# Parity-split layout for the high/low float32r operands and the value weights, with matching access patterns for matmuls, norms and attention keys

A Trainium2 kernel in Tile, reviewed for correctness before it was run.

## The reference

~~~python
import math
import jax
import jax.numpy as jnp
from jax import lax
import numpy as np
D_MODEL = 2048
BATCH = 1
SEQ = 256
DEPTH = 2
DIFF_HEADS = 8
DIFF_HEAD_DIM = 64
DIFF_WIDTH = DIFF_HEADS * 2 * DIFF_HEAD_DIM
PARTIAL_ROPE_DIM = DIFF_HEAD_DIM // 4
MLA_HEADS = 8
MLA_Q_RANK = 512
MLA_KV_RANK = 256
MLA_NOPE_DIM = 128
MLA_ROPE_DIM = 64
MLA_V_DIM = 128
MLA_WIDTH = MLA_HEADS * MLA_V_DIM
IN_SIZES = (DIFF_WIDTH, DIFF_WIDTH, DIFF_WIDTH, MLA_Q_RANK, MLA_KV_RANK, MLA_ROPE_DIM, D_MODEL, D_MODEL)
IN_COLS = 3 * DIFF_WIDTH + MLA_Q_RANK + MLA_KV_RANK + MLA_ROPE_DIM + 2 * D_MODEL
D_FF = -((-8 * D_MODEL) // (3 * 256)) * 256
PLE_DIM = 256
ROPE_THETA = 500000.0
Q_BLOCK = 128
NORM_EPS = 1e-6
SUBLN_EPS = 1e-5
kernel_name = 'hybrid_diffattn_mla_gated_encoder'
def rmsnorm(x, g, eps=NORM_EPS):
    xf = x.astype(jnp.float32)
    y = xf * lax.rsqrt(jnp.mean(xf * xf, axis=-1, keepdims=True) + eps)
    return (y * g.astype(jnp.float32)).astype(x.dtype)
def rope_tables(positions, dim):
    inv_freq = ROPE_THETA ** (-jnp.arange(0, dim, 2, dtype=jnp.float32) / dim)
    ang = positions.astype(jnp.float32)[..., None] * inv_freq
    return jnp.cos(ang), jnp.sin(ang)
def apply_rope(x, cos, sin):
    x1, x2 = jnp.split(x.astype(jnp.float32), 2, axis=-1)
    c = cos[:, :, None, :]
    s = sin[:, :, None, :]
    return jnp.concatenate([x1 * c - x2 * s, x2 * c + x1 * s], axis=-1).astype(x.dtype)
def apply_partial_rope(x, cos, sin):
    return jnp.concatenate([apply_rope(x[..., :PARTIAL_ROPE_DIM], cos, sin), x[..., PARTIAL_ROPE_DIM:]], axis=-1)
def to_blocks(t):
    b, s = t.shape[:2]
    return jnp.swapaxes(t.reshape((b, s // Q_BLOCK, Q_BLOCK) + t.shape[2:]), 0, 1)
def from_blocks(t):
    t = jnp.swapaxes(t, 0, 1)
    return t.reshape((t.shape[0], t.shape[1] * t.shape[2]) + t.shape[3:])
def diff_attention(q, k, v, lam):
    b, s = q.shape[:2]
    qh = q.reshape(b, s, DIFF_HEADS, 2, DIFF_HEAD_DIM)
    kh = k.reshape(b, s, DIFF_HEADS, 2, DIFF_HEAD_DIM)
    scale = DIFF_HEAD_DIM ** -0.5
    def one_block(qb):
        scores = jnp.einsum('bqhcd,bkhcd->bhcqk', qb, kh).astype(jnp.float32) * scale
        probs = jax.nn.softmax(scores, axis=-1)
        weights = probs[:, :, 0] - lam * probs[:, :, 1]
        return jnp.einsum('bhqk,bkhe->bqhe', weights.astype(v.dtype), v)
    return from_blocks(lax.map(one_block, to_blocks(qh)))
def latent_attention(q_nope, q_rope, k_nope, k_rope, v):
    scale = (MLA_NOPE_DIM + MLA_ROPE_DIM) ** -0.5
    def one_block(qs):
        qn, qr = qs
        scores = (jnp.einsum('bqhd,bkhd->bhqk', qn, k_nope).astype(jnp.float32)
                  + jnp.einsum('bqhr,bkr->bhqk', qr, k_rope).astype(jnp.float32)) * scale
        probs = jax.nn.softmax(scores, axis=-1)
        return jnp.einsum('bhqk,bkhd->bqhd', probs.astype(v.dtype), v)
    return from_blocks(lax.map(one_block, (to_blocks(q_nope), to_blocks(q_rope))))
def setup_inputs(seed: int = 0) -> dict:
    key = jax.random.key(seed)
    ks = iter(jax.random.split(key, 32))
    f32 = jnp.float32
    def w(shape, fan_in):
        return jax.random.normal(next(ks), shape, f32) * (fan_in ** -0.5)
    def gain(shape):
        return 1.0 + 0.02 * jax.random.normal(next(ks), shape, f32)
    x = jax.random.normal(next(ks), (BATCH, SEQ, D_MODEL), f32)
    p = jax.random.normal(next(ks), (DEPTH, BATCH, SEQ, PLE_DIM), f32)
    offsets = jax.random.randint(next(ks), (BATCH, 1), 0, SEQ, dtype=jnp.int32)
    positions = jnp.arange(SEQ, dtype=jnp.int32)[None, :] + offsets
    return {
        'x': x,
        'p': p,
        'positions': positions,
        'g_mix': gain((DEPTH, D_MODEL)),
        'w_in': w((DEPTH, D_MODEL, IN_COLS), D_MODEL),
        'lambda_q1': 0.1 * jax.random.normal(next(ks), (DEPTH, DIFF_HEAD_DIM), f32),
        'lambda_k1': 0.1 * jax.random.normal(next(ks), (DEPTH, DIFF_HEAD_DIM), f32),
        'lambda_q2': 0.1 * jax.random.normal(next(ks), (DEPTH, DIFF_HEAD_DIM), f32),
        'lambda_k2': 0.1 * jax.random.normal(next(ks), (DEPTH, DIFF_HEAD_DIM), f32),
        'g_subln': gain((DEPTH, 2 * DIFF_HEAD_DIM)),
        'g_q_latent': gain((DEPTH, MLA_Q_RANK)),
        'w_q_up': w((DEPTH, MLA_Q_RANK, MLA_HEADS * (MLA_NOPE_DIM + MLA_ROPE_DIM)), MLA_Q_RANK),
        'g_kv_latent': gain((DEPTH, MLA_KV_RANK)),
        'w_kv_up': w((DEPTH, MLA_KV_RANK, MLA_HEADS * (MLA_NOPE_DIM + MLA_V_DIM)), MLA_KV_RANK),
        'w_branch_diff': w((DEPTH, DIFF_WIDTH, D_MODEL), DIFF_WIDTH),
        'w_branch_mla': w((DEPTH, MLA_WIDTH, D_MODEL), MLA_WIDTH),
        'w_out': w((DEPTH, D_MODEL, D_MODEL), D_MODEL),
        'g_ffn': gain((DEPTH, D_MODEL)),
        'w_gate_up': w((DEPTH, D_MODEL, 2 * D_FF), D_MODEL),
        'w_down': w((DEPTH, D_FF, D_MODEL), D_FF),
        'w_ple_in': w((DEPTH, PLE_DIM, D_MODEL), PLE_DIM),
        'g_ple': gain((DEPTH, D_MODEL)),
        'w_ple_gate': w((DEPTH, D_MODEL, D_MODEL), D_MODEL),
        'g_final': gain((D_MODEL,)),
    }
def reference(x, p, positions, g_mix, w_in, lambda_q1, lambda_k1, lambda_q2, lambda_k2, g_subln,
              g_q_latent, w_q_up, g_kv_latent, w_kv_up, w_branch_diff, w_branch_mla, w_out,
              g_ffn, w_gate_up, w_down, w_ple_in, g_ple, w_ple_gate, g_final):
    f32 = jnp.float32
    b, s, _ = x.shape
    cos_p, sin_p = rope_tables(positions, PARTIAL_ROPE_DIM)
    cos_m, sin_m = rope_tables(positions, MLA_ROPE_DIM)
    split_at = [int(c) for c in np.cumsum(IN_SIZES)[:-1]]
    for i in range(DEPTH):
        lam_init = 0.8 - 0.6 * math.exp(-0.3 * i)
        h = rmsnorm(x, g_mix[i])
        z = h @ w_in[i]
        dq, dk, dv, cq, ckv, kr, ga, gb = jnp.split(z, split_at, axis=-1)
        dq = apply_partial_rope(dq.reshape(b, s, 2 * DIFF_HEADS, DIFF_HEAD_DIM), cos_p, sin_p)
        dk = apply_partial_rope(dk.reshape(b, s, 2 * DIFF_HEADS, DIFF_HEAD_DIM), cos_p, sin_p)
        dv = dv.reshape(b, s, DIFF_HEADS, 2 * DIFF_HEAD_DIM)
        lam = (jnp.exp(jnp.sum(lambda_q1[i].astype(f32) * lambda_k1[i].astype(f32)))
               - jnp.exp(jnp.sum(lambda_q2[i].astype(f32) * lambda_k2[i].astype(f32))) + lam_init)
        od = diff_attention(dq, dk, dv, lam)
        od = rmsnorm(od, g_subln[i], SUBLN_EPS) * (1.0 - lam_init)
        y_diff = od.reshape(b, s, DIFF_WIDTH) @ w_branch_diff[i]
        qf = (rmsnorm(cq, g_q_latent[i]) @ w_q_up[i]).reshape(b, s, MLA_HEADS, MLA_NOPE_DIM + MLA_ROPE_DIM)
        q_nope = qf[..., :MLA_NOPE_DIM]
        q_rope = apply_rope(qf[..., MLA_NOPE_DIM:], cos_m, sin_m)
        kvf = (rmsnorm(ckv, g_kv_latent[i]) @ w_kv_up[i]).reshape(b, s, MLA_HEADS, MLA_NOPE_DIM + MLA_V_DIM)
        k_nope = kvf[..., :MLA_NOPE_DIM]
        v_mla = kvf[..., MLA_NOPE_DIM:]
        k_rope = apply_rope(kr[:, :, None, :], cos_m, sin_m)[:, :, 0, :]
        om = latent_attention(q_nope, q_rope, k_nope, k_rope, v_mla)
        y_mla = om.reshape(b, s, MLA_WIDTH) @ w_branch_mla[i]
        merged = jax.nn.sigmoid(ga) * y_diff + jax.nn.sigmoid(gb) * y_mla
        x = x + merged @ w_out[i]
        gu = rmsnorm(x, g_ffn[i]) @ w_gate_up[i]
        gate, up = jnp.split(gu, 2, axis=-1)
        x = x + (jax.nn.silu(gate) * up) @ w_down[i]
        e = p[i] @ w_ple_in[i]
        x = x + jax.nn.sigmoid(rmsnorm(x, g_ple[i]) @ w_ple_gate[i]) * e
    return rmsnorm(x, g_final)
_drawn_inputs = setup_inputs
def setup_inputs(seed=0):
    import zlib
    import numpy as np
    out = dict(_drawn_inputs(seed))
    spreads = {}
    factors = {'g_mix': 3.196,
     'g_subln': 5.048,
     'g_q_latent': 8.0,
     'g_kv_latent': 8.0,
     'g_ffn': 3.364,
     'g_ple': 153.422,
     'g_final': 23.891}
    for name, (base, spread) in spreads.items():
        noise = np.random.default_rng([zlib.crc32(name.encode()), seed]).standard_normal(out[name].shape)
        drawn = base * np.exp(spread * noise) if base else spread * noise
        out[name] = jnp.asarray(drawn.astype(out[name].dtype))
    for name, factor in factors.items():
        out[name] = (out[name] * factor).astype(out[name].dtype)
    return out
~~~

## The kernel before

This version passed the check below.

~~~python
import itertools
import math
from contextlib import ExitStack
import numpy as np
import concourse.bass as bass
import concourse.tile as tile
from concourse import mybir
from concourse._compat import with_exitstack
from concourse.masks import make_identity
F32 = mybir.dt.float32
F32R = mybir.dt.float32r
I32 = mybir.dt.int32
AF = mybir.ActivationFunctionType
ALU = mybir.AluOpType
AX = mybir.AxisListType
P = 128
T = 256
DM = 2048
NC = DM // P
DEPTH = 2
DH = 8
MH = 8
QR = 512
KVR = 256
DFF = 5632
NF = DFF // P
PLE = 256
THETA = 500000.0
EPS = 1e-6
SUB_EPS = 1e-5
MLA_SCALE = (128 + 64) ** -0.5
FF_PARTS = ((0, 14), (14, 28), (28, 44))
PT = 8
W_BUFS = 4
WARM = 8
BOTH = 4
PAD = 96
STEP = 48
NO_SYNC = mybir.DependencyInfo(mybir.DependencyClass.NoSync, mybir.DependencyReason.DATA)
TWO_PI = 2.0 * math.pi
C1 = 6.28125
C2 = float(np.float32(math.floor((TWO_PI - C1) * 2.0**20) / 2.0**20))
C3 = float(np.float32(TWO_PI - C1 - C2))
ROUND = 12582912.0
PI_IN = float(np.nextafter(np.float32(math.pi), np.float32(0)))
@with_exitstack
def encoder(ctx, tc, x, p, positions, cols, lams, wq, wk, wv, wcq, wckv, wkr, wga, wgb,
            w_q_up, w_kn, w_v, w_bd, w_bm, w_out, w_gate, w_up, w_down, w_pin, w_pg, rope_c, out):
    nc = tc.nc
    V, A, PE = nc.vector, nc.scalar, nc.tensor
    PSUM = bass.MemoryType.PSUM
    pool = lambda name, bufs=1, **k: ctx.enter_context(tc.tile_pool(name=name, bufs=bufs, **k))
    const = pool("const")
    wts = pool("wts")
    tmp = pool("tmp")
    stat = pool("stat")
    ps_mm = pool("ps_mm", 4, space=PSUM)
    ps_s = pool("ps_s", 2, space=PSUM)
    ps_at = pool("ps_at", 2, space=PSUM)
    def scratch(tag, bufs, n=T):
        return tmp.tile([P, n], F32, tag=tag, name=tag, bufs=bufs)
    def bank(ps=ps_at, tag="at", name="at", shape=(P, 2 * T)):
        return ps.tile(list(shape), F32, tag=tag, name=name)
    def tt(o, a, b, op):
        return V.tensor_tensor(out=o, in0=a, in1=b, op=op)
    def stt(o, a, s, b, op0, op1):
        return V.scalar_tensor_tensor(out=o, in0=a, scalar=s, in1=b, op0=op0, op1=op1)
    def ts(o, a, s1, s2, op0, op1=ALU.bypass):
        return V.tensor_scalar(out=o, in0=a, scalar1=s1, scalar2=s2, op0=op0, op1=op1)
    ua = [const.tile([P, 2 * T], F32R, name=f"ua{j}") for j in range(NC)]
    ub = [const.tile([P, 2 * T], F32R, name=f"ub{j}") for j in range(NC)]
    def slot(name):
        return lambda j, dt=F32: const.tile([P, 2, T], dt, tag=f"{name}{j}", name=f"{name}{j}")
    fa, fb, fc = slot("fa"), slot("fb"), slot("fc")
    def operand(t):
        return t.rearrange("p c t -> p (c t)")
    xT = const.tile([P, NC, T], F32, name="xT")
    gcol = const.tile([P, cols.shape[1] + PAD], F32, name="gcol")[:, : cols.shape[1]]
    rc = const.tile([P, rope_c.shape[1]], F32, name="rc")
    nc.scalar.dma_start(gcol, cols)
    off = {}
    at = 0
    for name, n in COLS:
        off[name] = at
        at += n
    def g(name, i=0):
        return gcol[:, off[name] + i : off[name] + i + 1]
    ident = const.tile([P, P], F32, name="ident")
    make_identity(nc, ident)
    ones = const.tile([P, P], F32, name="ones")
    V.memset(ones, 1.0)
    swap = rc[:, 4 : 4 + P]
    aside = [fa(j) for j in range(5)]
    posi = aside[0][:, 0, :].bitcast(I32)
    posf = aside[0][:, 1, :]
    def tables():
        V.tensor_copy(posf, posi)
        got = []
        for i, name in enumerate("pm"):
            ang, k, r, a = (aside[j + i][:, m, :] for j in (1, 3) for m in range(2))
            ts(ang, posf, rc[:, 2 * i : 2 * i + 1], None, ALU.mult)
            ts(k, ang, 1.0 / TWO_PI, ROUND, ALU.mult, ALU.add)
            ts(k, k, ROUND, None, ALU.subtract)
            stt(r, k, -C1, ang, ALU.mult, ALU.add)
            stt(r, k, -C2, r, ALU.mult, ALU.add)
            stt(r, k, -C3, r, ALU.mult, ALU.add)
            ts(r, r, PI_IN, -PI_IN, ALU.min, ALU.max)
            stt(a, r, -1.0, r, ALU.mult, ALU.min)
            ts(a, a, math.pi / 2, None, ALU.add)
            cs = const.tile([P, T], F32, name="cos_" + name)
            sn = const.tile([P, T], F32, name="sin_" + name)
            A.activation(cs, a, AF.Sin)
            A.activation(sn, r, AF.Sin)
            ts(sn, sn, rc[:, 2 * i + 1 : 2 * i + 2], None, ALU.mult)
            got += [cs, sn]
        return got
    neg_lam = const.tile([P, DEPTH], F32, name="neg_lam")
    gsub = const.tile([P, DEPTH], F32, name="gsub")
    lam_s = const.tile([P, DEPTH, 2], F32, name="lam_s")
    lam_in = tmp.tile([P, 2, T], F32, tag="E", name="lam_in", bufs=2).rearrange("p l (f d) -> p l f d", f=4)
    def small_loads():
        for o, i in (
            (rc, rope_c),
            (posi, positions.to_broadcast([P, T])),
            (lam_in, lams.to_broadcast([P, DEPTH * 256]).rearrange("p (l f d) -> p l f d", l=DEPTH, f=4)),
        ):
            tc.keep_in_program_order(nc.sync.dma_start(o, i))
    def lambdas():
        prs = fb(2)
        for i in range(DEPTH):
            lam_init = 0.8 - 0.6 * math.exp(-0.3 * i)
            pr = prs[:, i, :128].rearrange("p (f d) -> p f d", f=2)
            tt(pr, lam_in[:, i, 0:2, :], lam_in[:, i, 2:4, :], ALU.mult)
            V.tensor_reduce(out=lam_s[:, i, :], in_=pr, axis=AX.X, op=ALU.add)
            A.activation(lam_s[:, i, :], lam_s[:, i, :], AF.Exp)
            tt(neg_lam[:, i : i + 1], lam_s[:, i, 1:2], lam_s[:, i, 0:1], ALU.subtract)
            ts(neg_lam[:, i : i + 1], neg_lam[:, i : i + 1], -lam_init, None, ALU.add)
            ts(gsub[:, i : i + 1], g("g_subln", i), 1.0 - lam_init, None, ALU.mult)
    def piece(src, n):
        w = wts.tile([P, PT * P], F32, tag="w32", name="w32", bufs=W_BUFS)
        lo = wts.tile([P, PT * P], F32R, tag="wlo", name="wlo", bufs=3)
        if not step:
            step.append(wts.tile([P, STEP], F32, tag="step", name="step", bufs=1))
            nc.gpsimd.memset(step[0], 0.0)
        hi = wts.tile([P, PT * P], F32R, tag="whi", name="whi", bufs=3)
        m = n * P
        dst = w[:, :m]
        if len(src.shape) == 3:
            dst = dst.rearrange("p (a b) -> p a b", a=src.shape[1])
        nc.sync.dma_start(dst, src)
        last_split[:] = A.activation(hi[:, :m], w[:, :m], AF.Copy), tt(lo[:, :m], w[:, :m], hi[:, :m].bitcast(F32), ALU.subtract)
        if chores:
            with after_splits():
                chores.pop(0)()
        return hi, lo
    def squared(c):
        for j in range(c // 2, c // 2 + 2):
            sq0.append(fb(j))
            A.activation(sq0[j], xT[:, 2 * j : 2 * j + 2, :], AF.Square)
            if j:
                tt(sq0[0], sq0[0], sq0[j], ALU.add)
    last_split, last_mm, chores, sq0, step = [], [], [], [], []
    def after_splits():
        stack = ExitStack()
        for i in last_split:
            stack.enter_context(tc.issue_after(i.ins))
        return stack
    def emit(acc, hi, lo, at, us, first, last, whole):
        for j, u in enumerate(us):
            s, start, stop = slice((at + j) * P, (at + j + 1) * P), first and j == 0, last and j == len(us) - 1
            if whole:
                PE.matmul(acc[:, :T], hi[:, s], u[:, :T], start=start, stop=False)
                PE.matmul(acc[:, :T], hi[:, s], u[:, T:], start=False, stop=False)
                PE.matmul(acc[:, :T], lo[:, s], u[:, :T], start=False, stop=stop)
            else:
                PE.matmul(acc, hi[:, s], u, start=start, stop=False)
                PE.matmul(acc[:, T:], lo[:, s], u[:, :T], start=False, stop=stop)
    def product(src, us, whole=False):
        acc = bank(ps_mm, "mm", "mm")
        n = len(us)
        for a in range(0, n, PT):
            m = min(PT, n - a)
            hi, lo = piece(src[:, a * P : (a + m) * P], m)
            emit(acc, hi, lo, 0, us[a : a + m], a == 0, a + m == n, whole)
        return acc[:, :T] if whole else acc
    def pair(src, us):
        n = len(us)
        hi, lo = piece(src.rearrange("n p m -> p n m"), 2 * n)
        for j in range(2):
            acc = bank(ps_mm, "mm", "mm")
            emit(acc, hi, lo, j * n, us, True, True, False)
            yield acc
    def joined(acc, o=None):
        t = scratch("join", 3)
        A.activation(t, acc[:, T:], AF.Copy)
        o = scratch("a", 4) if o is None else o
        tt(o, acc[:, :T], t, ALU.add)
        return o
    def split(u, src, gain=None):
        hi, lo = u[:, :T], u[:, T:]
        if gain is None:
            return A.activation(hi, src, AF.Copy), tt(lo, src, hi.bitcast(F32), ALU.subtract)
        return A.activation(hi, src, AF.Copy, scale=gain), stt(lo, src, gain, hi.bitcast(F32), ALU.mult, ALU.subtract)
    def rsqrt(src, n, eps, width):
        v, y, a = (stat.tile([P, 2 * DH], F32, tag="r" + s, name="r" + s, bufs=2)[:, :width] for s in "vya")
        ts(v, src, 1.0 / n, eps, ALU.mult, ALU.add)
        ts(y.bitcast(I32), v.bitcast(I32), -0.5, 1597463007.0, ALU.mult, ALU.add)
        for _ in range(3):
            stt(a, y, -0.5, y, ALU.mult, ALU.mult)
            tt(a, a, v, ALU.mult)
            stt(y, a, 1.5, y, ALU.add, ALU.mult)
        return y
    def square_into(acc, src, first):
        if first:
            A.activation(acc, src, AF.Square)
        else:
            sq = scratch("sq", 2)
            A.activation(sq, src, AF.Square)
            tt(acc, acc, sq, ALU.add)
    def norm(sums, n):
        s = bank()
        for j, a in enumerate(sums):
            for b in range(2):
                PE.matmul(s[:, b : b + 1], a[:, b * P : (b + 1) * P], ones[:, 0:1], start=j + b == 0, stop=j + b == len(sums))
        return rsqrt(s[:, 0:2], n, EPS, 2)
    def spread(col, copied=True):
        dg = stat.tile([P, 2, P], F32, tag="dg", name="dg", bufs=1)
        for b in range(2):
            ts(dg[:, b, :], ident, col[:, b : b + 1], None, ALU.mult)
        s = bank()
        PE.matmul(s[:, :T], ones, dg, start=True, stop=True)
        if not copied:
            return s[:, :T]
        row = stat.tile([P, T], F32, tag="row", name="row", bufs=2)
        A.activation(row, s[:, :T], AF.Copy)
        return row
    def normed(sums, one, two):
        got = [joined(one())]
        col = norm(sums, DM)
        got.append(joined(two()))
        return spread(col), col, got
    def squares():
        return stat.tile([P, T], F32, tag="ssq", name="ssq", bufs=2)
    def stream(us, gain):
        acc = squares()
        def add(c):
            split(us[c], xT[:, c, :], g(gain, c))
            square_into(acc, xT[:, c, :], c == 0)
        return acc, add
    def accumulate(n, acc):
        tt(xT[:, n, :], xT[:, n, :], acc[:, :T], ALU.add)
        tt(xT[:, n, :], xT[:, n, :], acc[:, T:], ALU.add)
    krs = [const.tile([P, 2 * T], F32R, name=f"kr{j}") for j in range(2)]
    for t in krs:
        nc.gpsimd.memset(t.bitcast(F32), 0.0)
    def rotated(a, c_, s_, o=None):
        r = bank()
        PE.matmul(r[:, :T], swap, a, start=True, stop=True)
        t = scratch("sh", 2)
        tt(t, r[:, :T], s_, ALU.mult)
        tt(a, a, c_, ALU.mult)
        tt(a, a, t, ALU.add)
        if o is None:
            for j, t in enumerate(krs):
                split(t[64 * j : 64 * j + 64], a[64 * j : 64 * j + 64])
        else:
            split(o, a)
    def three(q, k):
        return [(q[:, :T], k[:, T:]), (q[:, T:], k[:, :T]), (q[:, :T], k[:, :T])]
    def scores(*maps):
        Ss = [bank(ps_s, "S", "S", (P, 2, T)) for _ in maps]
        for b in range(2):
            for j in range(len(maps[0])):
                for S, pairs in reversed(list(zip(Ss, maps))):
                    q, k = pairs[j]
                    PE.matmul(S[:, b, :], q[:, b * P : (b + 1) * P], k, start=j == 0, stop=j == len(pairs) - 1)
        return Ss
    def exps(S, E, scale):
        nm, sm, rs = (stat.tile([P, 2], F32, tag=t, name=t, bufs=4) for t in ("nm", "sm", "rsum"))
        V.tensor_reduce(out=nm, in_=S, axis=AX.X, op=ALU.max, negate=True)
        ts(nm, nm, scale, None, ALU.mult)
        for b in range(2):
            last_exp[0] = A.activation(E[:, b, :], S[:, b, :], AF.Exp, bias=nm[:, b : b + 1], scale=scale, accum_out=sm[:, b : b + 1])
        V.reciprocal(out=rs, in_=sm)
        return rs
    def turned(W, parts=False):
        tp = bank(shape=(P, 2, T))
        for kb in range(2):
            for b in range(2):
                PE.transpose(tp[:, kb, b * P : (b + 1) * P], W[:, b, kb * P : (kb + 1) * P], ident)
        wt = [tmp.tile([P, 2, T], F32R if parts else F32, tag="wt", name="wt", bufs=4) for _ in range(1 + parts)]
        A.activation(wt[0], tp, AF.Copy)
        if not parts:
            return wt[0]
        tt(wt[1], tp, wt[0].bitcast(F32), ALU.subtract)
        return wt
    def head(vals, kb, h):
        return vals[:, kb, h // 4, (h % 4) * P : (h % 4 + 1) * P]
    def weights(tag="E", dt=F32):
        return tmp.tile([P, 2, T], dt, tag=tag, name=tag, bufs=2)
    last_exp = [None]
    ROPE16 = [(j + 8) if j < 8 else (j - 8) if j < 16 else j for j in range(32)]
    def values(src, us, load=None):
        vals = stat.tile([P, 2, 2, 512], F32, tag="vals", name="vals", bufs=1)
        n = len(us)
        order = [(half, a, 2) for half in range(2) for a in range(0, n, 2)]
        if load:
            order = [(half, a, 1) for a in range(BOTH) for half in range(2)] + [s for s in order if s[1] >= BOTH]
        banks = {}
        for half, a, m in order:
            if a == 0:
                banks[half] = [bank(ps_mm, "mm", "mmv") for _ in range(2)]
            if load and not half:
                load(a, m)
            hi, lo = piece(src[half][:, a * 512 : (a + m) * 512], 4 * m)
            for j in range(m):
                s = slice(j * 512, (j + 1) * 512)
                for b in range(2):
                    xh = us[a + j][:, b * P : (b + 1) * P]
                    xl = us[a + j][:, T + b * P : T + (b + 1) * P]
                    PE.matmul(banks[half][b], xh, hi[:, s], start=a + j == 0, stop=False)
                    PE.matmul(banks[half][b], xl, hi[:, s], start=False, stop=False)
                    last_mm[:] = [PE.matmul(banks[half][b], xh, lo[:, s], start=False, stop=a + j == n - 1)]
            if half or a + m < n:
                yield
            if a + m == n:
                for b in range(2):
                    A.activation(vals[:, b, half, :], banks[half][b], AF.Copy)
                if not half:
                    yield vals
    A.activation(lam_s[:, 0, :], ones[:, 0:2], AF.Copy)
    warm = bank()
    for _ in range(WARM):
        PE.matmul(warm[:, :P], ones, ones, start=True, stop=True)
    def load(c, m):
        tc.keep_in_program_order(nc.sync.dma_start(xT[:, c : c + m, :], x[:, c : c + m, :]))
        if c + m == NC:
            small_loads()
        for j in range(c, c + m):
            split(ua[j], xT[:, j, :], g("g_mix0", j))
    for L in range(DEPTH):
        steps = values(wv[L], ua, None if L else load)
        for vd in steps:
            if L == 0 and vd is not None:
                chores.extend(lambda c=c: squared(c) for c in range(0, NC, 4))
                for _ in range(4):
                    next(steps)
                with after_splits():
                    rcol = norm([sq0[0][:, j, :] for j in range(2)], DM)
                    next(steps)
                    R = spread(rcol)
                    cos_p, sin_p, cos_m, sin_m = tables()
                    lambdas()
                break
            if L:
                next(steps)
                rcol = norm([acc], DM)
                next(steps)
                R = spread(rcol)
                break
        for v in steps:
            vd = vd if v is None else v
        for b in range(2):
            ts(vd[:, b], vd[:, b], rcol[:, b : b + 1], None, ALU.mult)
        cr, sr, crm, srm = (t[:, j, :] for t in (fc(0), fc(1)) for j in range(2))
        for o, t in ((cr, cos_p), (sr, sin_p), (crm, cos_m), (srm, sin_m)):
            tt(o, t, R, ALU.mult)
        qk = [(ub[h], operand(fa(h, F32R))) for h in range(DH)]
        def queries_keys(h):
            for which, w in enumerate((wq, wk)):
                a = joined(product(w[L, h], ua))
                sh = scratch("sh", 2)
                V.stream_shuffle(sh, a, ROPE16)
                tt(sh, sh, sr, ALU.mult)
                tt(a, a, cr, ALU.mult)
                tt(a, a, sh, ALU.add)
                split(qk[h][which], a)
        cq, ckv = ub[8:12], ub[12:14]
        qn, kn, qr = [], [], ub[14:]
        def latent(us, w, raws):
            ss = squares()
            for c in range(len(us)):
                tt(raws[c], joined(product(w[L, c], ua)), R, ALU.mult)
                square_into(ss, raws[c], c == 0)
            return ss
        def latent_norm(us, gain, raws, col):
            rl = spread(col)
            for c in range(len(us)):
                stt(raws[c], raws[c], g(f"{gain}{L}", c), rl, ALU.mult, ALU.mult)
                split(us[c], raws[c])
        def keys_up(n):
            for acc in pair(w_kn[L, n : n + 2], ckv):
                kn.append(operand(fb(len(kn), F32R)))
                split(kn[-1], joined(acc))
        def queries_up(n):
            for acc in pair(w_q_up[L, n : n + 2], cq):
                if n < MH:
                    qn.append(operand(fa(len(qn), F32R)))
                    split(qn[-1], joined(acc))
                else:
                    if n > MH:
                        qr.append(operand(fc(len(qr) - 2, F32R)))
                    at = qr[len(qr) - 1] if n > MH else qr[ropes[0]]
                    rotated(joined(acc), cos_m, sin_m, at)
                    ropes[0] += 1
        ropes = [0]
        raws = [t[:, m, :] for t in (fb(5), fb(6), fb(7)) for m in range(2)]
        rq, rkv = raws[:4], raws[4:]
        skv = latent(ckv, wckv, rkv)
        sq = latent(cq, wcq, rq)
        col = norm([skv], KVR)
        queries_keys(0)
        latent_norm(ckv, "g_kv_latent", rkv, col)
        col = norm([sq], QR)
        queries_keys(1)
        latent_norm(cq, "g_q_latent", rq, col)
        def beside():
            for h in range(2, DH):
                if h < 6:
                    keys_up(2 * h - 4)
                elif h == 7:
                    rotated(joined(product(wkr[L, 0], ua)), crm, srm)
                yield
                queries_keys(h)
                yield
            settle(0)
            for n in (8, 0, 2, 10):
                queries_up(n)
                yield
            settle(4)
            for n in (4, 6):
                queries_up(n)
        def gate(w, store, n):
            tt(store(n), joined(product(w[L, n], ua)), R, ALU.mult)
        def gate_a(n):
            if n % 2 == 0:
                gas.append(fa(n // 2))
            return gas[n // 2][:, n % 2, :]
        def gate_b(n):
            if n % 2 == 0:
                gbs.append(fb(n // 2))
            return gbs[n // 2][:, n % 2, :]
        gas, gbs = [], []
        def sigmoid(sg):
            si = A.activation(sg, sg, AF.Sigmoid)
            tc.add_manual_dep(si.ins, last_exp[0].ins.name, NO_SYNC, reason="one change of tables")
        fill = beside()
        od, ods = [], ub[:8]
        ssd = stat.tile([P, 2 * DH], F32, tag="ssd", name="ssd", bufs=1)
        def diff_weights(h):
            q, k = qk[h]
            E = [weights(), weights("E1")]
            halves = [slice(c * 64, (c + 1) * 64) for c in range(2)]
            r = [exps(S, e, 0.125) for S, e in zip(scores(*(three(q[d], k[d]) for d in halves)), E)]
            ts(r[1], r[1], neg_lam[:, L : L + 1], None, ALU.mult)
            for b in range(2):
                A.activation(E[0][:, b, :], E[0][:, b, :], AF.Copy, scale=r[0][:, b : b + 1])
                stt(E[0][:, b, :], E[1][:, b, :], r[1][:, b : b + 1], E[0][:, b, :], ALU.mult, ALU.add)
            return E[0]
        def diff_out(h, W):
            wt = turned(W)
            yield
            o = bank()
            for b in range(2):
                for kb in range(2):
                    PE.matmul(o[:, b * P : (b + 1) * P], wt[:, kb, b * P : (b + 1) * P], head(vd, kb, h), start=kb == 0, stop=kb == 1)
            f = fa(h)
            od.append(f[:, 0, :])
            A.activation(od[h], o[:, :T], AF.Copy)
            for b in range(2):
                A.activation(f[:, 1, :P], od[h][:, b * P : (b + 1) * P], AF.Square, accum_out=ssd[:, 2 * h + b : 2 * h + b + 1])
        def settle(h0):
            rd = rsqrt(ssd[:, 2 * h0 : 2 * h0 + 8], P, SUB_EPS, 8)
            for h in range(h0, h0 + 4):
                t = bank()
                for b in range(2):
                    o, j = od[h][:, b * P : (b + 1) * P], 2 * (h - h0) + b
                    ts(o, o, rd[:, j : j + 1], None, ALU.mult)
                    PE.transpose(t[:, b * P : (b + 1) * P], o, ident)
                split(ods[h], t[:, :T], gsub[:, L : L + 1])
        def pipelined(weigh, put, heads, step):
            W = weigh(0)
            for h in range(heads):
                step()
                nxt = weigh(h + 1) if h + 1 < heads else None
                out = put(h, W)
                next(out)
                step()
                next(out, None)
                W = nxt
        pipelined(diff_weights, diff_out, DH, lambda: next(fill, None))
        for _ in fill:
            pass
        vm, = (v for v in values(w_v[L], ckv) if v is not None)
        oms = ub[8:]
        todo = iter(range(NC))
        def mla_weights(h):
            E = weights()
            S, = scores(three(qn[h], kn[h]) + three(qr[h // 2], krs[h % 2]))
            r = exps(S, E, MLA_SCALE)
            for b in range(2):
                ts(E[:, b, :], E[:, b, :], r[:, b : b + 1], None, ALU.mult)
            return E
        def mla_out(h, W):
            v = head(vm, slice(None), h)
            vs = weights("E1", F32R)
            vh, vl = vs[:, :, :P], vs[:, :, P:]
            A.activation(vh, v, AF.Copy)
            tt(vl, v, vh.bitcast(F32), ALU.subtract)
            wh, wl = turned(W, True)
            yield
            o = bank()
            for kb in range(2):
                for j, (a, b) in enumerate(((vh, wh), (vh, wl), (vl, wh))):
                    PE.matmul(o[:, :T], a[:, kb, :], b[:, kb, :], start=kb + j == 0, stop=kb + j == 3)
            split(oms[h], o[:, :T])
        pipelined(mla_weights, mla_out, MH, lambda: gate(wga, gate_a, next(todo)))
        for n in range(NC):
            gate(wgb, gate_b, n)
        ms = ua
        for n in range(NC):
            ga, gb = (t[n // 2][:, n % 2, :] for t in (gas, gbs))
            sigmoid(ga)
            sigmoid(gb)
            yd = joined(product(w_bd[L, n], ods))
            tt(yd, yd, ga, ALU.mult)
            ym = joined(product(w_bm[L, n], oms))
            tt(ym, ym, gb, ALU.mult)
            tt(yd, yd, ym, ALU.add)
            split(ms[n], yd)
        acc, add = stream(ub, f"g_ffn{L}")
        for n in range(NC):
            accumulate(n, product(w_out[L, n], ms))
            add(n)
        R, _, pre = normed([acc], lambda: product(w_gate[L, 0], ub), lambda: product(w_up[L, 0], ub))
        pT, es = ua[14:], []
        raw = fb(0)
        nc.scalar.dma_start(raw, p[L])
        for c in range(2):
            split(pT[c], raw[:, c, :])
        for part, (f0, f1) in enumerate(FF_PARTS):
            for f in range(f0, f1):
                a = pre.pop(0) if pre else joined(product(w_gate[L, f], ub))
                tt(a, a, R, ALU.mult)
                s = scratch("sig", 2)
                A.activation(s, a, AF.Sigmoid)
                tt(a, a, s, ALU.mult)
                tt(a, a, R, ALU.mult)
                b = pre.pop(0) if pre else joined(product(w_up[L, f], ub))
                tt(b, b, a, ALU.mult)
                split(ua[f - f0], b)
            last = part == len(FF_PARTS) - 1
            if last:
                acc, add = stream(ub, f"g_ple{L}")
            for n in range(NC):
                accumulate(n, product(w_down[L, n][:, f0 * P : f1 * P], ua[: f1 - f0]))
                if part == 1 and n % 2 == 0:
                    es.append(fa(n // 2))
                    for j, acc_ in enumerate(pair(w_pin[L, n : n + 2], pT)):
                        joined(acc_, es[-1][:, j, :])
                if last:
                    add(n)
        R, _, pre = normed([acc], lambda: product(w_pg[L, 0], ub), lambda: product(w_pg[L, 1], ub))
        final = L == DEPTH - 1
        if final:
            sums = [squares(), squares()]
            def add(n):
                square_into(sums[n // (NC - 1)], xT[:, n, :], n % (NC - 1) == 0)
                A.activation(xT[:, n, :], xT[:, n, :], AF.Copy, scale=g("g_final", n))
        else:
            acc, add = stream(ua, f"g_mix{L + 1}")
        for n in range(NC):
            if final and n == NC - 1:
                a = scratch("a", 4)
                tt(a, product(w_pg[L, n], ub, True), R, ALU.mult)
            else:
                a = pre.pop(0) if pre else joined(product(w_pg[L, n], ub))
                tt(a, a, R, ALU.mult)
            s = scratch("sig", 2)
            A.activation(s, a, AF.Sigmoid)
            tt(s, s, es[n // 2][:, n % 2, :], ALU.mult)
            tt(xT[:, n, :], xT[:, n, :], s, ALU.add)
            add(n)
    R = spread(norm(sums, DM), copied=False)
    for n, m in ((0, 1), (1, 1), (2, 2), (4, 4), (8, 4), (12, 4)):
        o = xT[:, n : n + m, :]
        tt(o, o, R[:, None, :].to_broadcast([P, m, T]), ALU.mult)
        nc.sync.dma_start(out[:, n : n + m, :], o)
COLS = [("g_mix0", 16), ("g_mix1", 16), ("g_ffn0", 16), ("g_ffn1", 16), ("g_ple0", 16), ("g_ple1", 16), ("g_final", 16),
        ("g_q_latent0", 4), ("g_q_latent1", 4), ("g_kv_latent0", 2), ("g_kv_latent1", 2), ("g_subln", 2)]
def rope_constants():
    c = np.zeros((P, 4 + P), np.float32)
    f32 = np.float32
    for base, dim in ((0, 16), (2, 64)):
        inv = f32(THETA) ** (-np.arange(0, dim, 2, dtype=f32) / f32(dim))
        for q in range(P):
            d = q % 64
            if d < dim:
                c[q, base] = inv[d % (dim // 2)]
                c[q, base + 1] = -1.0 if d < dim // 2 else 1.0
    for q in range(P):
        c[q, 4 + (q ^ 32)] = 1.0
    return c
def tiles(w):
    d, k, n = w.shape
    w = w.reshape(d, k // P, P, n // P, P).transpose(0, 3, 2, 1, 4)
    return np.ascontiguousarray(w).reshape(d, n // P, P, k)
def wide(w):
    d, k, n = w.shape
    w = w.reshape(d, k // P, P, n // 512, 512).transpose(0, 3, 2, 1, 4)
    return np.ascontiguousarray(w).reshape(d, n // 512, P, k // P * 512)
def columns(v):
    return v.reshape(-1, P).T
def laid_out(a):
    a = {k: np.asarray(v) for k, v in a.items()}
    w_in = a["w_in"]
    cut = np.cumsum([0, 1024, 1024, 1024, QR, KVR, 64, DM, DM])
    z = [w_in[:, :, cut[j] : cut[j + 1]] for j in range(8)]
    up = a["w_q_up"].reshape(DEPTH, QR, MH, 192)
    kv = a["w_kv_up"].reshape(DEPTH, KVR, MH, 256)
    flat = lambda w: w.reshape(w.shape[0], w.shape[1], -1)
    named = {f"{n}{i}": a[n][i] for n in ("g_mix", "g_ffn", "g_ple", "g_q_latent", "g_kv_latent") for i in range(DEPTH)}
    named["g_final"] = a["g_final"]
    named["g_subln"] = a["g_subln"]
    return {
        "x": np.ascontiguousarray(a["x"][0].T.reshape(NC, P, T).transpose(1, 0, 2)),
        "p": np.ascontiguousarray(a["p"][:, 0].transpose(0, 2, 1).reshape(DEPTH, 2, P, T).transpose(0, 2, 1, 3)),
        "positions": np.ascontiguousarray(a["positions"]),
        "cols": np.ascontiguousarray(np.concatenate([columns(named[n]) for n, _ in COLS], axis=1)),
        "lams": np.ascontiguousarray(np.stack([a["lambda_q1"], a["lambda_q2"], a["lambda_k1"], a["lambda_k2"]], axis=1).reshape(1, -1)),
        "wq": tiles(z[0]), "wk": tiles(z[1]), "wv": wide(z[2]), "wcq": tiles(z[3]), "wckv": tiles(z[4]),
        "wkr": tiles(np.concatenate([z[5], z[5]], axis=2)), "wga": tiles(z[6]), "wgb": tiles(z[7]),
        "w_q_up": tiles(np.concatenate([flat(up[..., :128]), flat(up[..., 128:])], axis=2)),
        "w_kn": tiles(flat(kv[..., :128])), "w_v": wide(flat(kv[..., 128:])),
        "w_bd": tiles(a["w_branch_diff"]), "w_bm": tiles(a["w_branch_mla"]), "w_out": tiles(a["w_out"]),
        "w_gate": tiles(a["w_gate_up"][:, :, :DFF]), "w_up": tiles(a["w_gate_up"][:, :, DFF:]),
        "w_down": tiles(a["w_down"]), "w_pin": tiles(a["w_ple_in"]), "w_pg": tiles(a["w_ple_gate"]),
        "rope_c": rope_constants(),
    }
def kernel(**inputs):
    import concourse.bacc as bacc
    from concourse.bass_utils import run_bass_kernel_spmd
    nc = bacc.Bacc("TRN2", target_bir_lowering=False, num_devices=1, dynamic_dma_scratch_size=8192)
    arrays, args = {}, []
    for name, a in laid_out(inputs).items():
        arrays[f"in_{name}"] = a
        args.append(nc.dram_tensor(f"in_{name}", a.shape, mybir.dt.from_np(a.dtype), kind="ExternalInput").ap())
    args.append(nc.dram_tensor("out_y", (P, NC, T), F32, kind="ExternalOutput").ap())
    with tile.TileContext(nc, schedule_with_timeline_sim=True) as tc:
        encoder(tc, *args)
    r = run_bass_kernel_spmd(nc, [arrays], core_ids=[0])
    y = r.results[0]["out_y"]
    return np.ascontiguousarray(y.transpose(2, 1, 0)).reshape(1, T, DM)
~~~

## The change

The change stores each activation operand as four runs of 128 columns: even tokens high, even tokens low, odd tokens high, odd tokens low. Projection matmuls then walk the moving operand with an inner step of 256 elements and still produce tokens in natural order. The value weights are laid out on the host with the same two-way interleave, so their moving reads have the same shape. Queries keep the plain layout. Keys, values and per-token norm columns go by parity, so attention sums over a permuted but consistent key order.

~~~diff
--- before.py
+++ after.py
@@ -73,8 +73,14 @@
         return lambda j, dt=F32: const.tile([P, 2, T], dt, tag=f"{name}{j}", name=f"{name}{j}")
     fa, fb, fc = slot("fa"), slot("fb"), slot("fc")
     def operand(t):
         return t.rearrange("p c t -> p (c t)")
+    def parts(u):
+        return u.rearrange("p (c h t) -> p h c t", c=2, h=2)
+    def in_turn(u):
+        return u.rearrange("p (c h t) -> p h t c", c=2, h=2)
+    def by_parity(row):
+        return row.rearrange("p (t c) -> p c t", c=2)
     xT = const.tile([P, NC, T], F32, name="xT")
     gcol = const.tile([P, cols.shape[1] + PAD], F32, name="gcol")[:, : cols.shape[1]]
     rc = const.tile([P, rope_c.shape[1]], F32, name="rc")
     nc.scalar.dma_start(gcol, cols)
@@ -167,15 +173,16 @@
         return stack
     def emit(acc, hi, lo, at, us, first, last, whole):
         for j, u in enumerate(us):
             s, start, stop = slice((at + j) * P, (at + j + 1) * P), first and j == 0, last and j == len(us) - 1
+            t = in_turn(u)
             if whole:
-                PE.matmul(acc[:, :T], hi[:, s], u[:, :T], start=start, stop=False)
-                PE.matmul(acc[:, :T], hi[:, s], u[:, T:], start=False, stop=False)
-                PE.matmul(acc[:, :T], lo[:, s], u[:, :T], start=False, stop=stop)
+                PE.matmul(acc[:, :T], hi[:, s], t[:, 0], start=start, stop=False)
+                PE.matmul(acc[:, :T], hi[:, s], t[:, 1], start=False, stop=False)
+                PE.matmul(acc[:, :T], lo[:, s], t[:, 0], start=False, stop=stop)
             else:
-                PE.matmul(acc, hi[:, s], u, start=start, stop=False)
-                PE.matmul(acc[:, T:], lo[:, s], u[:, :T], start=False, stop=stop)
+                PE.matmul(acc, hi[:, s], t, start=start, stop=False)
+                PE.matmul(acc[:, T:], lo[:, s], t[:, 0], start=False, stop=stop)
     def product(src, us, whole=False):
         acc = bank(ps_mm, "mm", "mm")
         n = len(us)
         for a in range(0, n, PT):
@@ -195,10 +202,14 @@
         A.activation(t, acc[:, T:], AF.Copy)
         o = scratch("a", 4) if o is None else o
         tt(o, acc[:, :T], t, ALU.add)
         return o
-    def split(u, src, gain=None):
-        hi, lo = u[:, :T], u[:, T:]
+    def split(u, src, gain=None, plain=False):
+        if plain:
+            hi, lo = u[:, :T], u[:, T:]
+        else:
+            src = by_parity(src)
+            hi, lo = (parts(u)[:, j] for j in range(2))
         if gain is None:
             return A.activation(hi, src, AF.Copy), tt(lo, src, hi.bitcast(F32), ALU.subtract)
         return A.activation(hi, src, AF.Copy, scale=gain), stt(lo, src, gain, hi.bitcast(F32), ALU.mult, ALU.subtract)
     def rsqrt(src, n, eps, width):
@@ -220,16 +231,16 @@
     def norm(sums, n):
         s = bank()
         for j, a in enumerate(sums):
             for b in range(2):
-                PE.matmul(s[:, b : b + 1], a[:, b * P : (b + 1) * P], ones[:, 0:1], start=j + b == 0, stop=j + b == len(sums))
+                PE.matmul(s[:, b : b + 1], by_parity(a)[:, b], ones[:, 0:1], start=j + b == 0, stop=j + b == len(sums))
         return rsqrt(s[:, 0:2], n, EPS, 2)
     def spread(col, copied=True):
         dg = stat.tile([P, 2, P], F32, tag="dg", name="dg", bufs=1)
         for b in range(2):
             ts(dg[:, b, :], ident, col[:, b : b + 1], None, ALU.mult)
         s = bank()
-        PE.matmul(s[:, :T], ones, dg, start=True, stop=True)
+        PE.matmul(s[:, :T], ones, dg.rearrange("p b t -> p t b"), start=True, stop=True)
         if not copied:
             return s[:, :T]
         row = stat.tile([P, T], F32, tag="row", name="row", bufs=2)
         A.activation(row, s[:, :T], AF.Copy)
@@ -263,11 +274,12 @@
         if o is None:
             for j, t in enumerate(krs):
                 split(t[64 * j : 64 * j + 64], a[64 * j : 64 * j + 64])
         else:
-            split(o, a)
+            split(o, a, plain=True)
     def three(q, k):
-        return [(q[:, :T], k[:, T:]), (q[:, T:], k[:, :T]), (q[:, :T], k[:, :T])]
+        k = parts(k)
+        return [(q[:, :T], k[:, 1]), (q[:, T:], k[:, 0]), (q[:, :T], k[:, 0])]
     def scores(*maps):
         Ss = [bank(ps_s, "S", "S", (P, 2, T)) for _ in maps]
         for b in range(2):
             for j in range(len(maps[0])):
@@ -315,13 +327,13 @@
             hi, lo = piece(src[half][:, a * 512 : (a + m) * 512], 4 * m)
             for j in range(m):
                 s = slice(j * 512, (j + 1) * 512)
                 for b in range(2):
-                    xh = us[a + j][:, b * P : (b + 1) * P]
-                    xl = us[a + j][:, T + b * P : T + (b + 1) * P]
-                    PE.matmul(banks[half][b], xh, hi[:, s], start=a + j == 0, stop=False)
-                    PE.matmul(banks[half][b], xl, hi[:, s], start=False, stop=False)
-                    last_mm[:] = [PE.matmul(banks[half][b], xh, lo[:, s], start=False, stop=a + j == n - 1)]
+                    xh, xl = (parts(us[a + j])[:, k, b] for k in range(2))
+                    wh, wl = (w[:, s].rearrange("p (c t) -> p t c", c=2) for w in (hi, lo))
+                    PE.matmul(banks[half][b], xh, wh, start=a + j == 0, stop=False)
+                    PE.matmul(banks[half][b], xl, wh, start=False, stop=False)
+                    last_mm[:] = [PE.matmul(banks[half][b], xh, wl, start=False, stop=a + j == n - 1)]
             if half or a + m < n:
                 yield
             if a + m == n:
                 for b in range(2):
@@ -373,9 +385,9 @@
                 V.stream_shuffle(sh, a, ROPE16)
                 tt(sh, sh, sr, ALU.mult)
                 tt(a, a, cr, ALU.mult)
                 tt(a, a, sh, ALU.add)
-                split(qk[h][which], a)
+                split(qk[h][which], a, plain=which == 0)
         cq, ckv = ub[8:12], ub[12:14]
         qn, kn, qr = [], [], ub[14:]
         def latent(us, w, raws):
             ss = squares()
@@ -395,9 +407,9 @@
         def queries_up(n):
             for acc in pair(w_q_up[L, n : n + 2], cq):
                 if n < MH:
                     qn.append(operand(fa(len(qn), F32R)))
-                    split(qn[-1], joined(acc))
+                    split(qn[-1], joined(acc), plain=True)
                 else:
                     if n > MH:
                         qr.append(operand(fc(len(qr) - 2, F32R)))
                     at = qr[len(qr) - 1] if n > MH else qr[ropes[0]]
@@ -606,9 +618,9 @@
     w = w.reshape(d, k // P, P, n // P, P).transpose(0, 3, 2, 1, 4)
     return np.ascontiguousarray(w).reshape(d, n // P, P, k)
 def wide(w):
     d, k, n = w.shape
-    w = w.reshape(d, k // P, P, n // 512, 512).transpose(0, 3, 2, 1, 4)
+    w = w.reshape(d, k // P, P, n // 512, 256, 2).transpose(0, 3, 2, 1, 5, 4)
     return np.ascontiguousarray(w).reshape(d, n // 512, P, k // P * 512)
 def columns(v):
     return v.reshape(-1, P).T
 def laid_out(a):
~~~

## The check

The check is the build for the chip, then a run in the instruction-level simulator with its race detector on. The run must end, and the outputs must be finite and agree with the reference within bounds. The ways it can end:

A. it passes
B. a data race: two accesses to the same memory (SBUF, PSUM or DRAM) that nothing orders, a PSUM bank conflict among them
C. a semaphore race: a wait that different increments can meet, or an increment or clear that is not ordered with a wait and can change what the wait sees
D. deadlock or hang: instructions wait on each other for ever, whether the build finds the cycle, the simulator stops, or the run times out
E. NaN or inf turns up in an output or on the way
F. wrong values: finite, but they differ from the reference by more than the check allows
G. a read of memory that was never written or still holds another tile's data, or an access out of bounds
H. the build refuses the kernel: no space, an operand or instruction that the hardware rules do not allow, or a check of the builder such as low-precision accumulation
I. the chip stops the program with an error

## The review, before the run

**Layout algebra.** `parts(u)` puts element (c, h, t) at column 256c + 128h + t. `split` writes `parts(u)[:, 0]` from `by_parity(src)`, so hi[c][t] = src[2t + c], and lo lands 128 columns further on. The two writes cover all 512 columns exactly once.

`in_turn(u)` reads in order h, t, c. Output column 256h + 2t + c is therefore token 2t + c, high then low. In `emit`, `acc[:, :T]` and `acc[:, T:]` keep their old meaning, and so does `t[:, 0]` in the low-weight and `whole` matmuls.

**Every split against its reader.**
- Plain writes: diff queries (`plain=which == 0`), `qn` (`plain=True`) and `qr` (through `rotated` with `o` given). All are read only as `q` in `three`, by `q[:, :T]` and `q[:, T:]`. Safe.
- Parity writes read by `emit` or `values`: `ua`, `cq`, `ckv`, `ods`, `oms`, `ms`, `pT`, the FFN products and the `stream` outputs. Safe.
- Parity writes read as keys: diff keys, `kn` and `krs`. `three` takes `parts(k)[:, 0]` and `[:, 1]`, so score column 128c + t is key 2t + c in both MLA terms. Safe.
- `ub` changes layout as it passes from queries to `ods`/`oms` and on to the FFN stream. Each reuse is rewritten in full before it is read, and Tile orders the reuse.

**Keys against values.** `values` uses `parts(us[a + j])[:, k, b]` as stationary, so `vals[:, b]` row t is token 2t + b. `turned` takes key block kb from `W[:, b, kb * P : ...]`, which is parity kb. `head(vd, kb, h)` and `head(vm, ...)` match it. Softmax max and sum do not depend on column order. Query rows stay natural, so `settle` and the transposes before `split(ods[h], ...)` are unaffected.

**Norm columns.** `norm` uses `by_parity(a)[:, b]`, so `col[t, b]` belongs to token 2t + b. `ts(vd[:, b], ..., rcol[:, b : b + 1])` matches. `spread` reads `dg` as `p t b`, giving column 2t + b, which is natural order. `R`, the latent norms and the final norm therefore stay in token order.

**Host weights.** `wide` reshapes to (..., 256, 2) and transposes with `5, 4`, so memory is (c, t) within each 512 block. The reader `"p (c t) -> p t c"` recovers column 2t + c. The slice `s` is exactly one 512 block, so pieces holding one or two blocks both work. `w_v` and `wv` both use this path.

**PSUM and ordering.** Output access patterns, start/stop flags, bank counts and instruction order are unchanged. The new overlapping bounding ranges of hi and lo can add at most false dependencies. lo already reads hi.

**Shapes and hardware rules.** Without `plain`, the ACT and DVE operands in `split` are all [P, 2, 128] (64 partitions for `krs`). The bitcast of a strided view has a precedent in `vh.bitcast(F32)`. The moving pattern `p h t c` has three free dimensions. Because h steps 128 over a t run of 128, it folds to [1, 256], [256, 2]. A moving shape that differs from the output shape was already accepted with `dg`. Partitions come from dim 0 only, and a step of 256 elements fits the 16-bit field described in the Trainium skill's SBUF page.

**Numerics.** The high/low split is element-wise identical. Only the attention summation order changes.

**Uninitialised reads.** `krs` is zeroed in full before half the partitions are written by parity. The other tiles are covered completely.

**Least trust.** The float32r moving operand whose innermost run is two elements, 1 KiB apart: `PE.matmul(acc, hi[:, s], t, ...)`. The earlier kernel never gave the PE a strided float32r moving operand. A builder rule demanding a unit inner step would refuse it. No such rule appears on the pages, and the inner count is even. Slower reads would cost time, not correctness.

Chances: A 0.78, B 0.03, C 0.01, D 0.02, E 0.01, F 0.05, G 0.01, H 0.08, I 0.01.

Forecast: A.

## The result

The version passed the check. It also gave the right result on a Trainium2 chip.

## Which parts matter

Each of these was run through the same check:

- the change without its part at lines 224 to 231 (from `PE.matmul(s[:, b : b + 1], a[:, b * P : (b + 1) * P], ones[:, 0:1], st`) of the kernel before: gave wrong values ("output 0 (1, 256, 2048): relative error 3.277e-02 (under 2e-2 is asked for); farthest at (0, 82, 1877): 3.794490098953247 for 13.483590126037598")
- the change without its part at lines 319 to 377 (from `xh = us[a + j][:, b * P : (b + 1) * P]`) of the kernel before: gave wrong values ("output 0 (1, 256, 2048): relative error 1.405e+00 (under 2e-2 is asked for); farthest at (0, 142, 977): 24.78864097595215 for -126.72198486328125")

## Why

The change holds because every place that stores an operand in the new order has readers that use the same order, and every per-token factor follows the same pairing of tokens with partitions.

**Projections.** `parts(u)` places element (c, h, t) at column 256c + 128h + t. `split` fills it with `hi, lo = (parts(u)[:, j] for j in range(2))` from `by_parity(src)`, so high element t of run c is token 2t + c. `in_turn(u)` reads in the order h, t, c and gives back high tokens 0 to 255, then low tokens 0 to 255. In `emit`, `acc[:, :T]` and `acc[:, T:]` therefore keep their meaning. Reading `u` plainly there would have mixed high and low parts and shuffled the tokens.

**Value rows and diff queries.** In `values`, `xh, xl = (parts(us[a + j])[:, k, b] for k in range(2))` takes the high and low parts of the same tokens, 2t + b. The moving read `rearrange("p (c t) -> p t c", c=2)` undoes the order that `wide` writes on the host.

The run that left out lines 319 to 377 gave a relative error of 1.405e+00. By the column map, the old slices would take even-token high as `xh` and odd-token high as `xl` for b = 0, and would read the weight columns permuted. The same part holds `split(qk[h][which], a, plain=which == 0)`. Without it the diff queries would be stored by parity but read as `q[:, :T]`. The run does not tell these breaks apart.

**Norm columns.** The run that left out lines 224 to 231 removed both the `norm` read and the `spread` read, and gave 3.277e-02 against a bound of 2e-2. With both in their old form they still agree with each other, so each `spread(norm(...))` yields a natural-order row.

The place that breaks is `ts(vd[:, b], vd[:, b], rcol[:, b : b + 1], None, ALU.mult)`. There row t of `vd[:, b]` is token 2t + b, but the old column holds token 128b + t. The error is modest probably because the per-token scales lie close together. That is inference, but it fits a scale misplaced between tokens and not a scramble of the data. Leaving out only one of the two reads would shuffle every `R`; this was not run.

**Keys.** `three` reads keys through `parts(k)` and queries plainly. Score column 128c + t is thus key 2t + c, the order in which `vals` holds its rows. `kn` and `krs` are both split by parity, so the two halves of an MLA score meet on the same key. One of them split with `plain=True` would be read with its high and low parts mixed and would add scores of different tokens (not run).

**Ordering.** The instruction list, the start and stop flags and the PSUM tiles are unchanged. Tile orders the reuse of `ub` between plain queries and parity `ods`, and each reuse writes all 512 columns before it is read. The race detector found nothing.

**Not settled.** No run removed the change in `emit`, `three`, `queries_up`, `rotated` or `wide` by itself, so those links rest on the index algebra and the pass. Nothing shown measures whether the new reads are faster or slower.

## On a chip

The result states that this version also gave the right result on a Trainium2 chip, so the strided float32r moving reads as this kernel uses them gave right values there. Their speed is not shown; the SBUF page of the Trainium skill ties full bandwidth to repeated accesses within a 16-byte line, and the new reads alternate between two places 1 KiB apart.

## The review in hindsight

The forecast was right. The deciding step was the listing of every split against its reader, plain for queries and by parity for the rest, together with the check that "`vals[:, b]` row t is token 2t + b".

The line on `ts(vd[:, b], ..., rcol[:, b : b + 1])` named the one consumer that the old norm columns would have broken with `spread` left old as well. The run without lines 224 to 231 supports it.

One thing could have been sharper. The review closed `norm` and `spread` as two separate matches. The old pair also agrees with itself, so the pair cancels in every `R`, and only the scaling of `vd` forces both to change. That would have shown which consumer carries the risk.

The place it trusted least, the float32r moving operand with an inner step of 256 elements, was accepted by the build and gave right values in the simulator and on the chip.

## What to carry to other kernels

When a change permutes how tokens are stored, list every writer and reader of each buffer and also every per-token factor that meets it. Here one misplaced row scale gave only 3.277e-02 against a bound of 2e-2, so a slip of this kind can sit close to the limit. A producer and a consumer that are permuted together can cancel, so look for any further place that uses the intermediate directly, as `rcol` is used on `vd`.
